# Forgetting attention, retention, gated delta rule and routed experts, final normalisation

A Trainium2 kernel in raw Bass, and a series of changes to it. Each change is traced through the code, then its result is given.

The kernel runs one layer on 512 tokens of width 1024: three token mixers share an input projection, and a two-level router then sends each token to two of 32 experts. It is written as one program per engine, with SBUF tensors placed at fixed offsets that are reused over time, eight PSUM banks, and explicit semaphores as the only order between engines. The expert part is a run-time loop, `passes`, of `n` passes with 16 units each; a unit handles a pair of experts with 64 token slots per expert. In a unit the Vector engine builds the selection and row numbers, Pool gathers rows of `h2d` into `xg`, TensorE transposes and multiplies, ScalarE and Vector evacuate the banks, and Pool scatters `oy` into `yd`. SP streams the expert weights into three slots, and after the last scatter the two results of each token are weighted, added and normalised.

## The inputs

The reference program's inputs, by name, type and shape:

~~~text
x: float32 [1, 512, 1024]
norm1_w: float32 [1, 1024]
w_in: float32 [1, 1024, 3852]
fox_forget_bias: float32 [1, 4]
gdn_conv_w: float32 [1, 4, 1536]
gdn_a_log: float32 [1, 4]
gdn_dt_bias: float32 [1, 4]
gdn_norm_w: float32 [1, 128]
w_out: float32 [1, 1024, 1024]
norm2_w: float32 [1, 1024]
router_group_w: float32 [1, 1024, 4]
router_group_b: float32 [1, 4]
router_expert_w: float32 [1, 1024, 32]
router_expert_b: float32 [1, 4, 8]
expert_w1: float32 [1, 4, 8, 1024, 256]
expert_w3: float32 [1, 4, 8, 1024, 256]
expert_w2: float32 [1, 4, 8, 256, 1024]
final_norm_w: float32 [1024]
~~~

## The kernel

This version passes the check below. Parts that the changes do not touch are left out, as marked.

~~~python
from contextlib import ExitStack
import math
import numpy as np
import concourse.bass as bass
from concourse import mybir
F32 = mybir.dt.float32
F32R = mybir.dt.float32r
I32 = mybir.dt.int32
U32 = mybir.dt.uint32
ACT = mybir.ActivationFunctionType
ALU = mybir.AluOpType
AX_X = mybir.AxisListType.X
P = 128
D = 1024
S = 512
T = S // P
KC = D // P
HK = KC // 2
NH = 4
HD = 64
GW = NH * P
EPS = 1e-6
NG = 4
EG = 8
NE = NG * EG
FF = 256
CAP = 64
PAIRS = NE // 2
NEG = -1e30
LEVELS = 6
FQ, FK, FV, FFG = 0, 256, 512, 768
RQ, RK, RV, RG = 772, 1028, 1284, 1540
GQ, GK, GV, GZ, GA, GB = 1796, 2308, 2820, 3332, 3844, 3848
WMAX = 260
GROUPS = [("n", "fv", FV, 260), ("n", "zb", GZ + 260, 260), ("n", "za", GZ, 260), ("n", "rg", RG, 256),
# ... lines 36 to 39 left out
NIN = len(GROUPS)
NOUT = 4
GR_IN = 2 * NIN
GR = GR_IN + 2 * NOUT
AFTER = {g: [] for g in range(GR_IN)}
# ... lines 45 to 56 left out
FOX = [(u // T, u % T) for u in range(NH * T)]
KSTEPS = len(FOX) + 2
PW = [S - j * P for j in range(T)]
POFF = [sum(PW[:j]) for j in range(T)]
# ... lines 61 to 118 left out
ORDER_A, ORDER_B = tensor_orders()
BANK = {}
# ... lines 121 to 123 left out
CONST = {}
# ... lines 125 to 130 left out
NCONST = _at
def constant_table():
    c = np.zeros((P, NCONST), np.float32)
    def put(name, v):
        a, n = CONST[name]
        c[:, a:a + n] = np.asarray(v, np.float32).reshape(P, n)
# ... lines 137 to 139 left out
    put("rankm", row < col)
    put("ident", row == col)
    put("strict", row < col)
    put("ones", np.ones((P, P)))
    put("negmask", np.where(col > row, NEG, 0.0))
    put("nM1", -((row % 2 == 0) & (col == row + 1)).astype(np.float32))
    lv = []
    for n in range(LEVELS):
        b = 2 << n
        lv.append(-((row // (2 * b) == col // (2 * b)) & (row % (2 * b) >= b) & (col % (2 * b) < b)).astype(np.float32))
    put("nM", np.stack(lv, 1))
    dm = []
    for h in range(NH):
        rel = np.arange(S)[None, :] - row
        dm.append(np.where(rel >= 0, np.exp(np.maximum(rel, 0) * math.log1p(-(2.0 ** (-5 - h)))), 0.0) * HD ** -0.5)
    put("dm", np.stack(dm, 1))
    lin = (np.arange(HD // 2, dtype=np.float32) / np.float32(HD // 2 - 1)).astype(np.float32)
    inv = (np.float32(1.0) / np.power(np.float32(10000.0), lin).astype(np.float32)).astype(np.float32)
    pos = (np.arange(T)[None, :] * P + row).astype(np.float32)
    ang = (pos[:, :, None] * inv[None, None, :]).astype(np.float32).astype(np.float64)
    put("cos", np.cos(ang))
    put("sin", np.sin(ang))
    put("iota", np.tile(np.arange(CAP), (P, 1)))
    put("tok1", pos + 1)
    put("thr", np.tile(np.arange(8) * CAP, (P, 1)))
    put("desc", np.tile(NE - np.arange(NE), (P, 1)))
    put("gdesc", np.tile(NG - np.arange(NG), (P, 1)))
    put("eps", np.full((P, 1), EPS))
    put("eps128", np.full((P, 1), EPS * P))
    return c
def build(nc, consts, x, n1w, w_in, foxb, convw, alog, dtb, gnw, w_out, n2w, rgw, rgb, rew, reb,
          ew1, ew3, ew2, fnw, out):
    KB = 1024
    BASE = 16512
    C0 = 0
    R1 = 17 * KB
    R2 = R1 + 32 * KB
    RM = R2 + 29 * KB
    R7 = RM + 16 * KB
    R8 = R7 + 12 * KB
    R9 = R8 + 12 * KB
    R5 = R9 + 20 * KB
    R4 = R5 + 8 * KB
    R3 = R4 + 20 * KB
    with ExitStack() as ctx:
        def at(name, shape, offset, dt=F32):
            return nc.alloc_sbuf_tensor_at(name, shape, dt, offset=BASE + offset)
        def sem(name):
            return ctx.enter_context(nc.semaphore(name))
        arena = ctx.enter_context(nc.sbuf_tensor("arena", [P, (229344 - BASE) // 4 - 16], F32))
        CT = at("CT", [P, NCONST], C0)
        def const(name, *dims):
            a, n = CONST[name]
            v = CT[:, a:a + n]
            return v if not dims else v.rearrange(dims[0], **dims[1])
        tri, ident, strict, negmask = const("tri"), const("ident"), const("strict"), const("negmask")
        ones, eps = const("ones"), const("eps")
        nM = const("nM", "p (l n) -> p l n", dict(l=LEVELS))
        dm = const("dm", "p (h n) -> p h n", dict(h=NH))
        cosT = const("cos", "p (t n) -> p t n", dict(t=T))
        sinT = const("sin", "p (t n) -> p t n", dict(t=T))
        q0 = -(-NCONST * 4 // 32) * 32
        PN1 = at("PN1", [P, KC], q0)
        PDT = at("PDT", [P, 4], q0 + 32)
        PAL = at("PAL", [P, 4], q0 + 64)
        PFB = at("PFB", [P, 4], q0 + 96)
        PRB = at("PRB", [P, NG + NE], q0 + 128)
        PCW = at("PCW", [P, 12, 4], q0 + 288)
        PGN = at("PGN", [P, P], q0 + 480)
# ... lines 209 to 234 left out
        PT = [at(f"PT{i}", [P, T, P], R9 + (16 + 2 * i) * KB) for i in range(2)]
        small = at("small", [P, 1024], R9 + 16 * KB)
        attnT = at("attnT", [P, T, NH, P], R5)
        def pair(name, slot):
            return [at(f"{name}{i}", [P, NH, P], R4 + (slot * 2 + i) * 2 * KB) for i in range(2)]
# ... lines 240 to 257 left out
        def sml(a, n):
            return small[:, a:a + n]
        GAB = sml(0, 32).rearrange("p (t n) -> p t n", t=T)
        FFT = sml(32, 16).rearrange("p (t n) -> p t n", t=T)
# ... lines 262 to 268 left out
        pb = [ctx.enter_context(nc.psum_tensor(f"bank{i}", [P, 512], F32)) for i in range(8)]
# ... lines 270 to 293 left out
        def psum(name):
            return pb[BANK[name][0]]
        def wait_full(e, name):
            b, n = BANK[name]
            e.wait_ge(full[b], n + 1)
        def release(ins, name):
            return ins.then_inc(free[BANK[name][0]], 1)
        tcol = {"v0": 8, "v1": 10, "k0": 4, "k1": 6, "q0": 0, "q1": 2}
        CONVN = {"v0": 0, "v1": 2, "k0": 4, "k1": 6, "q0": 8, "q1": 10}
        x2 = at("x2", [P, T, D], R3)
        SLOT = [113 * KB, 17 * KB, 65 * KB]
# ... lines 305 to 308 left out
        rtB = at("rtB", [P, 1024], R3 + 36 * KB)
        fnb = at("fnb", [P, D], R3 + 36 * KB)
        rw = at("rw", [P, KC, NG + NE], R3 + 40 * KB)
        assert R3 + 40 * KB + KC * (NG + NE) * 4 <= 229344 - BASE
# ... lines 313 to 318 left out
        hid = at("hid", [P, 2, P], R3 + 25 * KB)
        hidT = at("hidT", [P, 2, P], R3 + 26 * KB)
        sel = at("sel", [P, T, 2, CAP], R3 + 27 * KB)
        selw = at("selw", [P, T, 2, CAP], R3 + 29 * KB)
        emp = at("emp", [P, 1], R3 + 31 * KB)
        dst_i = [at(f"dst{i}", [P, 1], R3 + 31 * KB + 32 * (i + 1), I32) for i in range(3)]
        tok_i = [at(f"tok{i}", [P, 1], R3 + 31 * KB + 32 * (i + 4), I32) for i in range(3)]
        yt = [at(f"yt{i}", [P, 2, D], SLOT[0] + 8 * KB * i) for i in range(T)]
        jk = at("jk", [P, D], SLOT[0] + 32 * KB)
        rv4 = lambda a, n, w: (rtA if n == 0 else rtB)[:, a:a + T * w].rearrange("p (t n) -> p t n", t=T)
        Wt, rank, oh1, oh2, LG = rv4(0, 0, NE), rv4(128, 0, NE), rv4(256, 0, NE), rv4(384, 0, NE), rv4(512, 0, NG + NE)
        r1 = lambda i: rtA[:, 656 + 4 * i:660 + 4 * i]
        gm, gmx, gsum, gp, m1, m2, mm1, e2, den, gate0, gate1, ss2, r2, ssf, rf = (r1(i) for i in range(15))
        cmax = rtA[:, 720:721]
        npf = rtA[:, 721:722]
        npi = at("npi", [P, 1], R3 + 32 * KB + 4 * 736, I32)
        ml, t32, M32, ge = rv4(0, 1, NE), rv4(128, 1, NE), rv4(256, 1, NE), rv4(384, 1, NG)
        goh, gd, pen, t8 = rv4(400, 1, NG), rv4(416, 1, NG), rv4(432, 1, NG), rtB[:, 448:456]
        h2d = nc.dram_tensor("h2d", [S, D], F32, kind="Internal")
        yd = nc.dram_tensor("yd", [2 * S, D], F32, kind="Internal")
        w1v = ew1[0].rearrange("g e (p c) f -> (g e) p (c f)", c=KC)
        w3v = ew3[0].rearrange("g e (p c) f -> (g e) p (c f)", c=KC)
        w2v = ew2[0].rearrange("g e (p c) d -> (g e) p (c d)", c=2)
        outv = out[0].rearrange("(t p) d -> t p d", p=P)
        s_n2 = sem("s_n2"); ss2_done = sem("ss2_done"); h2_done = sem("h2_done"); s_h2d = sem("s_h2d")
        hT_done = sem("hT_done"); lg_done = sem("lg_done"); rexp_in = sem("rexp_in"); rexp_done = sem("rexp_done")
        m_done = sem("m_done"); route_done = sem("route_done"); s_fn = sem("s_fn")
        slots_freed = sem("slots_freed")
        w13_full = [sem(f"w13_full{i}") for i in range(3)]
        w2_full = [sem(f"w2_full{i}") for i in range(3)]
        sel_ready = sem("sel_ready"); idx_full = sem("idx_full"); idx_ready = sem("idx_ready"); gathered = sem("gathered")
        xt_full = sem("xt_full"); xt_ready = sem("xt_ready"); up_full = sem("up_full"); sa_ready = sem("sa_ready"); loop_self = sem("loop_self"); next_rank = sem("next_rank"); pool_step = sem("pool_step")
        hid_ready = sem("hid_ready"); ht_full = sem("ht_full"); ht_ready = sem("ht_ready")
        oyA = sem("oyA"); oyB = sem("oyB"); scattered = sem("scattered")
        s_y = [sem(f"s_y{t}") for t in range(T)]
        acc_done = sem("acc_done"); ssf_done = sem("ssf_done"); fin_done = sem("fin_done")
        def passes(e, unit, start=None, stop=None):
            e.wait_ge(route_done, 1)
            n = e.value_load(npi[0:1, 0:1], min_val=1, max_val=S // CAP)
            with e.Fori(0, n) as p:
                if start is not None:
                    start(p * PAIRS)
                with e.Fori(0, 5) as i:
                    for s in range(3):
                        unit(p * PAIRS + i * 3 + s, i * 3 + s, s, p * (6 if s == 0 else 5) + i, False)
                unit(p * PAIRS + 15, 15, 0, p * 6 + 5, True)
                if stop is not None:
                    stop(p)
            return n
        block = ctx.enter_context(nc.Block())
        @block.sync
        def _(sp):
            sp.dma_start(CT[:, :], consts).then_inc(s_const, 16)
            for t in range(T):
                sp.dma_start(X0[:, t, :], x[0, t * P:(t + 1) * P, :]).then_inc(s_x[t], 16)
            def granule(g):
                if g >= 3:
                    sp.wait_ge(wlo_done, g - 2)
                if g < GR_IN:
                    _, _, c0, w = GROUPS[g // 2]
                    src = w_in[0]
                else:
                    c0, w = 256 * ((g - GR_IN) // 2), 256
# ... lines 382 to 388 left out
            with nc.allow_non_contiguous_dma("small parameters"):
                npar = 0
                for dst, src in ((PN1[:, :], n1w[0].rearrange("(c p) -> p c", p=P)),
                                 (PDT[:, :], dtb[0:1, :].broadcast_to([P, 4])),
                                 (PAL[:, :], alog[0:1, :].broadcast_to([P, 4])),
                                 (PFB[:, :], foxb[0:1, :].broadcast_to([P, 4])),
                                 (PRB[:, 0:NG], rgb[0:1, :].broadcast_to([P, NG])),
                                 (PRB[:, NG:], reb.rearrange("a g e -> a (g e)").broadcast_to([P, NE])),
                                 (PGN[:, :], gnw[0:1, :].broadcast_to([P, P])),
                                 ):
                    sp.dma_start(dst, src).then_inc(s_par, 16)
# ... lines 400 to 404 left out
            for t in range(T):
                sp.dma_start(x2[:, t, :], x[0, t * P:(t + 1) * P, :]).then_inc(s_x2, 16)
            sp.dma_start(n2b[:, :], n2w[0:1, :].broadcast_to([P, D])).then_inc(s_n2, 16)
            sp.dma_start(rw[:, :, 0:NG], rgw[0].rearrange("(p c) g -> p c g", c=KC)).then_inc(s_n2, 16)
            sp.dma_start(rw[:, :, NG:], rew[0].rearrange("(p c) g -> p c g", c=KC)).then_inc(s_n2, 16)
            for g in range(GR_IN + 4, GR):
                granule(g)
            def load(U, q, s, use, last):
                sp.wait_ge(slots_freed, U + 1)
                es = bass.ds(q * 2, 2) if not isinstance(q, int) else slice(2 * q, 2 * q + 2)
                sp.dma_start(w13[s][:, :, 0, :], w1v[es].rearrange("e p n -> p e n")).then_inc(w13_full[s], 16)
                sp.dma_start(w13[s][:, :, 1, :], w3v[es].rearrange("e p n -> p e n")).then_inc(w13_full[s], 16)
                sp.dma_start(w2[s][:, :, :], w2v[es].rearrange("e p n -> p e n")).then_inc(w2_full[s], 16)
            for s in range(3):
                load(s, s, s, 0, False)
            sp.wait_ge(route_done, 1)
            sp.dma_start(fnb[:, :], fnw.rearrange("(a d) -> a d", a=1).broadcast_to([P, D])).then_inc(s_fn, 16)
            n = sp.value_load(npi[0:1, 0:1], min_val=1, max_val=S // CAP)
            with sp.Fori(0, n) as p:
# ... lines 424 to 427 left out
                with sp.If(p + 1 < n):
                    for s in range(3):
                        load(p * PAIRS + PAIRS + s, s, s, 0, False)
            sp.wait_ge(scattered, n * (PAIRS * 16))
            for t in range(T):
                sp.dma_start(yt[t][:, :, :], yd.ap().rearrange("(k t p) d -> t p k d", k=2, p=P)[t]).then_inc(s_y[t], 16)
# ... lines 434 to 438 left out
        def _(pe):
            order = {0: list(ORDER_A), 1: list(ORDER_B)}
            def begin(name):
                b, n = BANK[name]
                assert order[b // 4].pop(0) == name, name
                if n:
                    pe.wait_ge(free[b], n)
                return pb[b]
            def end(ins, name):
                ins.then_inc(full[BANK[name][0]], 1)
# ... lines 449 to 482 left out
            def four(name, f):
                ps = begin(name)
                for h in range(NH):
                    o = ps[:, h * P:(h + 1) * P]
                    m = f(h, o)
                end(m, name)
            def mm(o, l, r):
                return pe.matmul(o, l, r, start=True, stop=True)
            def task(k):
# ... lines 492 to 506 left out
                elif k[0] == "cB":
                    pe.wait_ge(cum_done, 2)
                    for h in range(NH):
                        four(("cB", h), lambda t, o: mm(o, c8[:, 4 * t + h:4 * t + h + 1].broadcast_to([P, P]), ident))
                elif k[0] == "ss":
                    for h in range(NH):
# ... lines 513 to 521 left out
                elif k[0] == "prep":
                    t = k[1]
                    tk = slice(t * P, (t + 1) * P)
                    pe.wait_ge(norm_done, 2 * NH)
                    four(("gcB", t), lambda h, o: mm(o, cum[:, 4 * t + h:4 * t + h + 1].broadcast_to([P, P]), ident))
                    four(("bB", t), lambda h, o: mm(o, beta[:, 4 * t + h:4 * t + h + 1].broadcast_to([P, P]), ident))
                    four(("KK", t), lambda h, o: mm(o, kT[:, h, tk], kT[:, h, tk]))
                    four(("QK", t), lambda h, o: mm(o, kT[:, h, tk], qT[:, h, tk]))
# ... lines 530 to 661 left out
            def indices(U):
                pe.wait_ge(sel_ready, U + 1)
                pe.wait_ge(idx_ready, U)
                for t in range(T):
                    m = pe.matmul(pb[0][:, 0:1], selw[:, t, :, :], ones[:, 0:1], start=(t == 0), stop=(t == T - 1))
                m.then_inc(idx_full, 1)
            def turn(U):
                pe.wait_ge(gathered, U * 16 + 16)
                pe.wait_ge(xt_ready, U)
                for c in range(KC):
                    m = pe.transpose(pb[1 + c // 4][:, (c % 4) * P:(c % 4 + 1) * P], xg[:, c * P:(c + 1) * P], ident)
                m.then_inc(xt_full, 1)
            def start(U0):
                indices(U0)
                turn(U0)
            def unit(U, q, s, use, last):
                if not last:
                    indices(U + 1)
                pe.wait_ge(xt_ready, U + 1)
                pe.wait_ge(w13_full[s], use * 32 + 32)
                pe.wait_ge(hid_ready, U)
                for c in range(KC):
                    for e in range(2):
                        r = slice(e * CAP, (e + 1) * CAP)
                        m = pe.matmul(pb[3][r, :], xT[:, c, r], w13[s][:, e, :, c * FF:(c + 1) * FF],
                                      start=(c == 0), stop=(c == KC - 1), skip_group_check=True)
                m.then_inc(up_full, 1)
                if not last:
                    turn(U + 1)
                pe.wait_ge(hid_ready, U + 1)
                pe.wait_ge(ht_ready, U)
                for c in range(2):
                    m = pe.transpose(pb[4][:, c * P:(c + 1) * P], hid[:, c, :], ident)
                m.then_inc(ht_full, 1)
                pe.wait_ge(ht_ready, U + 1)
                pe.wait_ge(w2_full[s], use * 16 + 16)
                pe.wait_ge(oyA, U)
                pe.wait_ge(oyB, U)
                for n in range(2):
                    for c in range(2):
                        for e in range(2):
                            r = slice(e * CAP, (e + 1) * CAP)
                            m = pe.matmul(pb[5 + n][r, :], hidT[:, c, r],
                                          w2[s][:, e, c * D + n * 512:c * D + (n + 1) * 512],
                                          start=(c == 0), stop=(c == 1), skip_group_check=True)
                m.then_inc(slots_freed, 1)
            passes(pe, unit, start)
        def weight_high(e, g):
            w = 256 if g >= GR_IN else GROUPS[g // 2][3]
            e.wait_ge(raw_full[g % 3], 16 * (g // 3 + 1))
            if g >= 2:
                e.wait_ge(gran_used, g - 1)
            e.activation(whi[g % 2][:, :, 0:w], raw[g % 3][:, :, 0:w], ACT.Copy).then_inc(whi_done, 1)
        @block.scalar
        def _(act):
            cnt = [0]
            def link(ins):
                cnt[0] += 1
                ins.then_inc(act_self, 1)
                act.wait_ge(act_self, cnt[0])
# ... lines 722 to 903 left out
            for t in range(T):
                act.wait_ge(h2_done, t + 1)
                act.dma_start(h2d.ap()[t * P:(t + 1) * P, :], h2[:, t, :]).then_inc(s_h2d, 16)
                for half in range(2):
                    name = ("hT", t, half)
# ... lines 909 to 919 left out
            def turned(U):
                act.wait_ge(xt_full, U + 1)
                act.wait_ge(up_full, U)
                act.activation(xT[:, 0:4, :], pb[1][:, :].rearrange("p (c n) -> p c n", n=P), ACT.Copy)
                act.activation(xT[:, 4:8, :], pb[2][:, :].rearrange("p (c n) -> p c n", n=P), ACT.Copy).then_inc(xt_ready, 1)
            def unit(U, q, s, use, last):
                act.wait_ge(up_full, U + 1)
                act.activation(sa[:, :], pb[3][:, 0:FF], ACT.Silu).then_inc(sa_ready, 1)
                if not last:
                    turned(U + 1)
                act.wait_ge(ht_full, U + 1)
                act.activation(hidT[:, :, :], pb[4][:, 0:2 * P].rearrange("p (c n) -> p c n", n=P), ACT.Copy).then_inc(ht_ready, 1)
                act.wait_ge(slots_freed, U + 4)
                act.wait_ge(scattered, U * 16)
                act.activation(oy[:, 512:D], pb[6][:, :], ACT.Copy).then_inc(oyB, 1)
            passes(act, unit, turned)
            for t in range(T):
                act.wait_ge(acc_done, t + 1)
# ... lines 938 to 941 left out
        def _(pool):
            cnt = [0]
            def link(ins):
                cnt[0] += 1
                ins.then_inc(pool_self, 1)
                pool.wait_ge(pool_self, cnt[0])
            def weight_low(g):
                w = 256 if g >= GR_IN else GROUPS[g // 2][3]
                pool.wait_ge(whi_done, g + 1)
                pool.tensor_tensor(wlo[g % 2][:, :, 0:w], raw[g % 3][:, :, 0:w], whi[g % 2][:, :, 0:w].bitcast(F32),
                                   ALU.subtract).then_inc(wlo_done, 1)
            def bc(m):
                return m.unsqueeze(1).broadcast_to([P, NH, P])
            weight_low(0)
            weight_low(1)
            def squares(k):
                for h in range(NH):
                    n = NH * k + h
                    pool.wait_ge(silu_done, NH + n + 1)
                    if n >= 4:
                        pool.wait_ge(norm_done, n - 3)
                    src = (kT if k == 0 else qT)[:, h, :]
                    pool.tensor_tensor(nrm[n % 4][:, :], src, src, ALU.mult).then_inc(sq_done, 1)
# ... lines 965 to 989 left out
            def rotary(r, n):
                pool.wait_ge(y_copied, n + 1)
                if n == 1:
                    pool.wait_ge(norm_done, 2 * NH)
                v = r[:, :, :].rearrange("p t (h s n) -> p t h s n", h=NH, s=2)
                t1, t2 = v[:, :, :, 0, :], v[:, :, :, 1, :]
                co = cosT.unsqueeze(2).broadcast_to([P, T, NH, 32])
                si = sinT.unsqueeze(2).broadcast_to([P, T, NH, 32])
                if n == 2:
                    pool.wait_ge(rot_done, 1)
                pool.tensor_tensor(rtmp[0][:, :, :, :], t1, co, ALU.mult)
                pool.tensor_tensor(rtmp[1][:, :, :, :], t2, si, ALU.mult)
                pool.tensor_tensor(rtmp[2][:, :, :, :], t1, si, ALU.mult)
                link(pool.tensor_tensor(rtmp[3][:, :, :, :], t2, co, ALU.mult))
                pool.tensor_tensor(t1, rtmp[0][:, :, :, :], rtmp[1][:, :, :, :], ALU.subtract)
                pool.tensor_tensor(t2, rtmp[2][:, :, :, :], rtmp[3][:, :, :, :], ALU.add).then_inc(rot_done, 1)
            for g in range(GR_IN):
                weight_low(g + 2)
                for k in AFTER[g]:
                    task(k)
            pool.wait_ge(og_done, T)
            pool.wait_ge(st_ready, T - 1)
            wait_full(pool, ("o", T - 1))
            o3 = kbg[:, :, :, :]
            pool.tensor_tensor(gsq[:, :, :, :], o3, o3, ALU.mult).then_inc(sqr_done, 1)
            pool.wait_ge(oret_done, NH)
            pool.tensor_tensor(osq[:, :, :], oret[:, :, :], oret[:, :, :], ALU.mult).then_inc(sqr_done, 1)
            for g in range(GR_IN, GR - 2):
                weight_low(g + 2)
            pool.wait_ge(s_h2d, 16 * T)
            def gather(U, s):
                pool.wait_ge(idx_ready, U + 1)
                pool.wait_ge(xt_full, U)
                pool.sem_inc(pool_step, 1)
                pool.indirect_dma_start(xg[:, :], None, h2d.ap()[:, :],
                                        bass.IndirectOffsetOnAxis(ap=tok_i[s][:, 0:1].bitcast(U32), axis=0),
                                        bounds_check=S - 1, oob_is_err=False).then_inc(gathered, 16)
            def unit(U, q, s, use, last):
                if not last:
                    gather(U + 1, (s + 1) % 3)
                pool.wait_ge(oyA, U + 1)
                pool.wait_ge(oyB, U + 1)
                pool.sem_inc(pool_step, 1)
                pool.indirect_dma_start(yd.ap()[:, :],
                                        bass.IndirectOffsetOnAxis(ap=dst_i[s][:, 0:1].bitcast(U32), axis=0),
                                        oy[:, :], None, bounds_check=2 * S - 1, oob_is_err=False).then_inc(scattered, 16)
            n = passes(pool, unit, lambda U0: gather(U0, 0))
        @block.vector
        def _(dve):
            cnt = [0]
            def link(ins):
                cnt[0] += 1
                ins.then_inc(dve_self, 1)
                dve.wait_ge(dve_self, cnt[0])
            def v4(name):
                return psum(name)[:, :].rearrange("p (h n) -> p h n", h=NH)
            dve.wait_ge(ssx_done, 1)
            link(dve.reciprocal(rx, ssx))
            for t in range(T):
                dve.tensor_scalar(X0[:, t, :], X0[:, t, :], rx[:, t:t + 1], None, ALU.mult).then_inc(xn_done, 1)
            for c in range(KC):
                name = ("xT", c)
                dve.wait_ge(hhi_done, c + 1)
                j = dve.scalar_tensor_tensor(out=hLo[:, c, :], in0=psum(name)[:, :], scalar=PN1[:, c:c + 1],
                                             in1=hHi[:, c, :].bitcast(F32), op0=ALU.mult, op1=ALU.subtract)
                release(j, name)
                dve.wait_ge(free[BANK[name][0]], BANK[name][1] + 1)
                dve.sem_inc(hlo_done, 1)
            def evac(n):
                kind, what, _, _ = GROUPS[n]
                if what not in CONVN:
                    return
                for b in range(2):
                    name = ("y", n, b)
                    i = CONVN[what] + b
                    blk = tcol[what] + b
                    dve.wait_ge(tap0_done, i + 1)
                    a = cacc[i % 2]
# ... lines 1068 to 1076 left out
            def gates():
                dve.wait_ge(y_copied, 1)
                dve.wait_ge(z_in, 1)
                dtv = PDT[:, :].unsqueeze(1).broadcast_to([P, T, 4])
                fbv = PFB[:, :].unsqueeze(1).broadcast_to([P, T, 4])
                dve.tensor_tensor(z8[:, :, 0:4], GAB[:, :, 0:4], dtv, ALU.add)
                link(dve.tensor_tensor(hv[:, :, 4:8], FFT, fbv, ALU.add))
# ... lines 1084 to 1098 left out
                t3 = lambda a: a.rearrange("p (t n) -> p t n", t=T)
                link(dve.tensor_tensor(t3(gg), sp8[:, :, 0:4], ea.unsqueeze(1).broadcast_to([P, T, 4]), ALU.mult))
                dve.tensor_scalar(t3(lf), sp8[:, :, 4:8], -1.0, None, ALU.mult)
                dve.tensor_scalar(gg, gg, -1.0, None, ALU.mult).then_inc(gates_done, 1)
            def task(k):
# ... lines 1104 to 1117 left out
                elif k[0] == "vt":
                    h = k[1]
                    wait_full(dve, k)
                    dve.wait_ge(gates_done, 1)
                    bv = beta.rearrange("p (t n) -> p t n", t=T)[:, :, h:h + 1].broadcast_to([P, T, P])
                    release(dve.tensor_tensor(vb[:, :, h, :], v4(k), bv, ALU.mult), k)
                    dve.wait_ge(free[BANK[k][0]], BANK[k][1] + 1)
# ... lines 1125 to 1132 left out
                elif k[0] == "kt":
                    for h in range(NH):
                        name = ("kt", h)
                        wait_full(dve, name)
                        f = lambda a: a.rearrange("p (t n) -> p t n", t=T)[:, :, h:h + 1].broadcast_to([P, T, P])
                        dve.tensor_tensor(kbg[:, :, h, :], v4(name), f(bgc), ALU.mult)
                        release(dve.tensor_tensor(ktail[:, :, h, :], v4(name), f(etl), ALU.mult), name)
# ... lines 1140 to 1166 left out
                elif k[0] == "lv":
                    _, pr, lv = k
                    mask = nM[:, lv, :].unsqueeze(1).broadcast_to([P, NH, P])
                    def update(name, dst, in1, op, s):
                        wait_full(dve, name)
                        release(dve.tensor_tensor(dst, v4(name), in1, op), name)
                        b, n = BANK[name]
                        dve.wait_ge(free[b], n + 1)
                        dve.sem_inc(s, 1)
# ... lines 1176 to 1261 left out
            o4 = oret[:, :, :].rearrange("p t (h n) -> p (t h) n", h=NH)
            j = dve.tensor_tensor(o4, o4, ssx4.unsqueeze(2).broadcast_to([P, 16, HD]), ALU.mult)
            j.then_inc(mix_done, 1)
            dve.wait_ge(mix_done, 2)
# ... lines 1266 to 1298 left out
            def top(src, desc, mx_, one, scratch, n):
                b = lambda a: a.unsqueeze(2).broadcast_to([P, T, n])
                link(dve.tensor_reduce(mx_, src, AX_X, ALU.max))
                link(dve.tensor_tensor(scratch, src, b(mx_), ALU.is_equal))
                link(dve.tensor_tensor(scratch, scratch, desc.unsqueeze(1).broadcast_to([P, T, n]), ALU.mult))
                link(dve.tensor_reduce(gmx, scratch, AX_X, ALU.max))
                link(dve.tensor_tensor(one, scratch, b(gmx), ALU.is_equal))
            gl, el = LG[:, :, 0:NG], LG[:, :, NG:]
            top(gl, const("gdesc"), gm, goh, ge, NG)
            dve.tensor_tensor(gd, gl, gm.unsqueeze(2).broadcast_to([P, T, NG]), ALU.subtract).then_inc(rexp_in, 1)
            link(dve.tensor_scalar(pen, goh, -1.0, -NEG, ALU.add, ALU.mult))
            e4 = lambda a: a.rearrange("p t (g e) -> p t g e", g=NG)
            for t in range(T):
                j = dve.tensor_tensor(ml[:, t, :].rearrange("p (g e) -> p g e", g=NG),
                                      el[:, t, :].rearrange("p (g e) -> p g e", g=NG),
                                      pen[:, t, :].unsqueeze(2).broadcast_to([P, NG, EG]), ALU.add)
            link(j)
            top(ml, const("desc"), m1, oh1, t32, NE)
            link(dve.scalar_tensor_tensor(out=ml, in0=oh1, scalar=3 * NEG, in1=ml, op0=ALU.mult, op1=ALU.add))
            top(ml, const("desc"), m2, oh2, t32, NE)
            dve.tensor_tensor(mm1, m2, m1, ALU.subtract).then_inc(rexp_in, 1)
            dve.tensor_tensor(M32, oh1, oh2, ALU.add).then_inc(m_done, 1)
            dve.wait_ge(m_done, 1)
            link(dve.tensor_tensor(t32, M32, const("tok1").unsqueeze(2).broadcast_to([P, T, NE]), ALU.mult))
            dve.scalar_tensor_tensor(out=Wt, in0=oh2, scalar=float(S), in1=t32, op0=ALU.mult, op1=ALU.add)
            dve.wait_ge(rexp_done, 1)
            link(dve.tensor_reduce(gsum, gd, AX_X, ALU.add))
            link(dve.reciprocal(gp, gsum))
            dve.wait_ge(rexp_done, 2)
            link(dve.tensor_scalar(den, e2, 1.0, None, ALU.add))
            link(dve.reciprocal(den, den))
            link(dve.tensor_tensor(gate0, gp, den, ALU.mult))
            dve.tensor_tensor(gate1, gate0, e2, ALU.mult)
            name = ("rank",)
            wait_full(dve, name)
            dve.tensor_copy(rank, psum(name)[:, 0:T * NE].rearrange("p (t n) -> p t n", t=T))
            link(dve.tensor_reduce(cmax, psum(name)[:, T * NE:(T + 1) * NE], AX_X, ALU.max))
            link(dve.tensor_scalar(t8, const("thr"), cmax, None, ALU.is_lt))
            link(dve.tensor_reduce(npf, t8, AX_X, ALU.add))
            dve.tensor_copy(npi[:, :], npf).then_inc(route_done, 1)
            def entries(U, q, s):
                dve.wait_ge(idx_full, U)
                ev = lambda a: a[:, :, bass.ds(q * 2, 2)] if not isinstance(q, int) else a[:, :, 2 * q:2 * q + 2]
                b = lambda a: ev(a).unsqueeze(3).broadcast_to([P, T, 2, CAP])
                it = const("iota").unsqueeze(1).broadcast_to([P, 2 * T, CAP]).rearrange("p (t e) n -> p t e n", t=T)
                link2(dve.tensor_tensor(sel[:, :, :, :], it, b(rank), ALU.is_equal), U * 3 + 1)
                dve.tensor_tensor(selw[:, :, :, :], sel[:, :, :, :], b(Wt), ALU.mult).then_inc(sel_ready, 1)
                dve.wait_ge(idx_full, U + 1)
                link2(dve.tensor_scalar(emp[:, :], pb[0][:, 0:1], 0.0, 4.0 * 2 * S, ALU.is_equal, ALU.mult), U * 3 + 2)
                link2(dve.scalar_tensor_tensor(out=dst_i[s][:, :], in0=pb[0][:, 0:1], scalar=-1.0, in1=emp[:, :],
                                               op0=ALU.add, op1=ALU.add), U * 3 + 3)
                dve.tensor_scalar(tok_i[s][:, :], dst_i[s][:, :], S - 1, None, ALU.bitwise_and).then_inc(idx_ready, 1)
            def link2(ins, n):
                ins.then_inc(loop_self, 1)
                dve.wait_ge(loop_self, n)
            def unit(U, q, s, use, last):
                if not last:
                    entries(U + 1, q + 1, (s + 1) % 3)
                dve.wait_ge(sa_ready, U + 1)
                dve.wait_ge(ht_full, U)
                v = lambda a: a.rearrange("q (p c) -> q p c", c=2)
                dve.tensor_tensor(hid[:, :, :].rearrange("q c p -> q p c"), v(sa[:, :]), v(pb[3][:, FF:2 * FF]),
                                  ALU.mult).then_inc(hid_ready, 1)
                dve.wait_ge(slots_freed, U + 4)
                dve.wait_ge(scattered, U * 16)
                dve.tensor_copy(oy[:, 0:512], pb[5][:, :]).then_inc(oyA, 1)
            def stop(p):
                dve.tensor_scalar(rank, rank, -float(CAP), None, ALU.add).then_inc(next_rank, 1)
                dve.wait_ge(next_rank, p + 1)
            dve.wait_ge(s_h2d, 16 * T)
            passes(dve, unit, lambda U0: entries(U0, 0, 0), stop)
            dve.wait_ge(s_fn, 16)
            for t in range(T):
                dve.wait_ge(s_y[t], 16)
                link(dve.scalar_tensor_tensor(out=x2[:, t, :], in0=yt[t][:, 0, :], scalar=gate0[:, t:t + 1],
                                              in1=x2[:, t, :], op0=ALU.mult, op1=ALU.add))
                dve.scalar_tensor_tensor(out=yt[t][:, 0, :], in0=yt[t][:, 1, :], scalar=gate1[:, t:t + 1],
                                         in1=x2[:, t, :], op0=ALU.mult, op1=ALU.add).then_inc(acc_done, 1)
            for t in range(T):
                dve.wait_ge(ssf_done, 2 * t + 2)
                link(dve.reciprocal(rf[:, t:t + 1], ssf[:, t:t + 1]))
                dve.scalar_tensor_tensor(out=x2[:, t, :], in0=yt[t][:, 0, :], scalar=rf[:, t:t + 1], in1=fnb[:, :],
                                         op0=ALU.mult, op1=ALU.mult).then_inc(fin_done, 1)
_INS = ["x", "norm1_w", "w_in", "fox_forget_bias", "gdn_conv_w", "gdn_a_log", "gdn_dt_bias", "gdn_norm_w", "w_out",
        "norm2_w", "router_group_w", "router_group_b", "router_expert_w", "router_expert_b",
        "expert_w1", "expert_w3", "expert_w2", "final_norm_w"]
_OUTS = [((1, S, D), "float32")]
def kernel(**inputs):
    import numpy as _np
    import concourse.bacc as _bacc
    from concourse import mybir as _mybir
    from concourse.bass_utils import run_bass_kernel_spmd as _run
    nc = _bacc.Bacc("TRN2", target_bir_lowering=False, num_devices=1)
    table = constant_table()
    arrays = {"const_dram": table}
    args = [nc.dram_tensor("const_dram", table.shape, _mybir.dt.from_np(table.dtype), kind="ExternalInput").ap()]
    for name in _INS:
        a = _np.ascontiguousarray(inputs[name])
        arrays[f"in_{name}_dram"] = a
        args.append(nc.dram_tensor(f"in_{name}_dram", a.shape, _mybir.dt.from_np(a.dtype), kind="ExternalInput").ap())
    for i, (shape, dtype) in enumerate(_OUTS):
        dt = _mybir.dt.from_np(_np.dtype(dtype))
        args.append(nc.dram_tensor(f"out_{i}_dram", shape, dt, kind="ExternalOutput").ap())
# ... lines 1402 to 1405 left out
~~~

## The check

Each version is built for the chip and then run in the instruction-level simulator with its race detector on. The run must end, and the outputs must be finite and agree with the reference within bounds. A version can fail by a data race (a PSUM bank conflict among them), a semaphore race, a deadlock, NaN or inf, wrong values, a read of memory that it has not written, or a refusal by the build. The simulator fills memory that was never written with NaN and refuses most reads of bytes that still belong to an earlier tile.

## Change 1, to the kernel above

~~~diff
--- before.py
+++ after.py
@@ -347,7 +347,7 @@
         w13_full = [sem(f"w13_full{i}") for i in range(3)]
         w2_full = [sem(f"w2_full{i}") for i in range(3)]
         sel_ready = sem("sel_ready"); idx_full = sem("idx_full"); idx_ready = sem("idx_ready"); gathered = sem("gathered")
-        xt_full = sem("xt_full"); xt_ready = sem("xt_ready"); up_full = sem("up_full"); sa_ready = sem("sa_ready"); loop_self = sem("loop_self"); next_rank = sem("next_rank"); pool_step = sem("pool_step")
+        xt_full = sem("xt_full"); xt_ready = sem("xt_ready"); up_full = sem("up_full"); sa_ready = sem("sa_ready"); loop_self = sem("loop_self"); next_rank = sem("next_rank")
         hid_ready = sem("hid_ready"); ht_full = sem("ht_full"); ht_ready = sem("ht_ready")
         oyA = sem("oyA"); oyB = sem("oyB"); scattered = sem("scattered")
         s_y = [sem(f"s_y{t}") for t in range(T)]
@@ -1020,7 +1020,6 @@
             def gather(U, s):
                 pool.wait_ge(idx_ready, U + 1)
                 pool.wait_ge(xt_full, U)
-                pool.sem_inc(pool_step, 1)
                 pool.indirect_dma_start(xg[:, :], None, h2d.ap()[:, :],
                                         bass.IndirectOffsetOnAxis(ap=tok_i[s][:, 0:1].bitcast(U32), axis=0),
                                         bounds_check=S - 1, oob_is_err=False).then_inc(gathered, 16)
@@ -1029,7 +1028,6 @@
                     gather(U + 1, (s + 1) % 3)
                 pool.wait_ge(oyA, U + 1)
                 pool.wait_ge(oyB, U + 1)
-                pool.sem_inc(pool_step, 1)
                 pool.indirect_dma_start(yd.ap()[:, :],
                                         bass.IndirectOffsetOnAxis(ap=dst_i[s][:, 0:1].bitcast(U32), axis=0),
                                         oy[:, :], None, bounds_check=2 * S - 1, oob_is_err=False).then_inc(scattered, 16)
~~~

The change removes the semaphore `pool_step` and the two `pool.sem_inc(pool_step, 1)` calls that stood between the waits and the indirect DMAs in the Pool engine's `gather` and `unit`. Two things are to be checked: whether no wait anywhere in the kernel depends on `pool_step`, and whether each indirect DMA still starts only after the waits on `idx_ready`, `xt_full`, `oyA` and `oyB` written before it.

`pool.sem_inc(pool_step, 1)` stands once in `gather` and once in `unit`, so a pass of 16 units raises the semaphore 32 times. No printed wait names it, and an increment holds no engine by itself. The engines that use the two DMAs count other semaphores: TensorE reads `xg` after `pe.wait_ge(gathered, U * 16 + 16)`, the writers of `oy` use `wait_ge(scattered, U * 16)`, and SP waits for `n * (PAIRS * 16)`. These counts come from the DMAs' own `.then_inc`, which stay.

In `gather` the two waits now stand directly before the DMA. The Trainium skill's DMA page says that a semaphore wait happens on the issuing sequencer before dispatch, so no increment is needed between them. `idx_ready` at `U + 1` comes from the instruction that writes `tok_i[s]`, after `dst_i[s]` was completed through `link2`. `xt_full` at `U` means that unit `U - 1` has been transposed out of `xg`. `oyA` and `oyB` gain one per unit, so `U + 1` means that columns 0 to 511 and 512 to 1023 of `oy` are filled before the scatter.

Verdict: it passes the check.

Result: the version passed the check.

## Change 2, to the kernel above

~~~diff
--- before.py
+++ after.py
@@ -1027,13 +1027,15 @@
             def unit(U, q, s, use, last):
                 if not last:
                     gather(U + 1, (s + 1) % 3)
-                pool.wait_ge(oyA, U + 1)
-                pool.wait_ge(oyB, U + 1)
+                pool.wait_ge(oyA, U + 2)
+                pool.wait_ge(oyB, U + 2)
                 pool.sem_inc(pool_step, 1)
                 pool.indirect_dma_start(yd.ap()[:, :],
                                         bass.IndirectOffsetOnAxis(ap=dst_i[s][:, 0:1].bitcast(U32), axis=0),
                                         oy[:, :], None, bounds_check=2 * S - 1, oob_is_err=False).then_inc(scattered, 16)
-            n = passes(pool, unit, lambda U0: gather(U0, 0))
+            pool.wait_ge(route_done, 1)
+            pool.dma_start(fnb[:, :], fnw.rearrange("(a d) -> a d", a=1).broadcast_to([P, D])).then_inc(scattered, 16)
+            passes(pool, unit, lambda U0: gather(U0, 0))
         @block.vector
         def _(dve):
             cnt = [0]
~~~

The change raises the Pool engine's waits on `oyA` and `oyB` from `U + 1` to `U + 2` and adds a Pool DMA into `fnb` that increments `scattered` by 16. Two things are to be checked: whether `oyA` and `oyB` reach `U + 2` for every unit, the last included, and whether each wait on `scattered` still covers the scatters it must follow.

Vector's copy into `oy[:, 0:512]` adds one to `oyA` per unit, and ScalarE's copy adds one to `oyB`. The units of `n` passes give 16n, while Pool's last unit, U = 16n - 1, now waits for 16n + 1. That wait can never be met.

The writers of `oy` wait for `scattered` at `U * 16`. The added DMA supplies 16 without a scatter, so for unit 1 that wait no longer shows that unit 0 has been scattered.

Both faults lie inside `passes`; an earlier one lies in the new DMA's destination. SP executes `sp.wait_ge(route_done, 1)` and loads `fnb[:, :]`, signalling `s_fn`. Pool executes `pool.wait_ge(route_done, 1)` and writes the same `fnb[:, :]`. Pool waits for no `s_fn`, and both DMAs are released by the same event, on two queues. The skill's DMA page states that only a waited completion semaphore orders DMAs. The two writes of `fnb` therefore race, and Pool issues its one before its first gather. Both carry `fnw`, so this overlap alone would leave a chip's bytes right.

Verdict: it fails with a data race.

Result: the version failed with a data race.

~~~text
RaceCondition: Single-core race (core 0)
WRITE(fnb_125) without proper synchronization with prior op WRITE(fnb_125) that updates s_fn to 16, but this WRITE only waited on s_fn >= 0. Both are SDMA packets (numbered per (queue, engine) ring, over the whole run, in the order their producers registered them): prior is packets on HWDGE queue of SP (qSPDynamicHW) engines 0,1,2,3,4,5,6,7,8,9,10,11,12,13,14,15 (#70 on engine 0); current is packets on SWDGE queue 0 (qPoolDynamic) engines 0,1,2,3,4,5,6,7,8,9,10,11,12,13,14,15 (#0 on engine 0): different DMA queues, and nothing but a waited semaphore orders packets across queues. Remedy: wait t [cut]
[cut]
~~~

## Change 3, to the kernel above

~~~diff
--- before.py
+++ after.py
@@ -1335,15 +1335,17 @@
             link(dve.tensor_reduce(cmax, psum(name)[:, T * NE:(T + 1) * NE], AX_X, ALU.max))
             link(dve.tensor_scalar(t8, const("thr"), cmax, None, ALU.is_lt))
             link(dve.tensor_reduce(npf, t8, AX_X, ALU.add))
+            for one_ahead in (idx_full, idx_ready, xt_full, xt_ready, up_full, hid_ready, ht_full, ht_ready, oyA, oyB):
+                dve.sem_inc(one_ahead, 1)
             dve.tensor_copy(npi[:, :], npf).then_inc(route_done, 1)
             def entries(U, q, s):
-                dve.wait_ge(idx_full, U)
+                dve.wait_ge(idx_full, U + 1)
                 ev = lambda a: a[:, :, bass.ds(q * 2, 2)] if not isinstance(q, int) else a[:, :, 2 * q:2 * q + 2]
                 b = lambda a: ev(a).unsqueeze(3).broadcast_to([P, T, 2, CAP])
                 it = const("iota").unsqueeze(1).broadcast_to([P, 2 * T, CAP]).rearrange("p (t e) n -> p t e n", t=T)
                 link2(dve.tensor_tensor(sel[:, :, :, :], it, b(rank), ALU.is_equal), U * 3 + 1)
                 dve.tensor_tensor(selw[:, :, :, :], sel[:, :, :, :], b(Wt), ALU.mult).then_inc(sel_ready, 1)
-                dve.wait_ge(idx_full, U + 1)
+                dve.wait_ge(idx_full, U + 2)
                 link2(dve.tensor_scalar(emp[:, :], pb[0][:, 0:1], 0.0, 4.0 * 2 * S, ALU.is_equal, ALU.mult), U * 3 + 2)
                 link2(dve.scalar_tensor_tensor(out=dst_i[s][:, :], in0=pb[0][:, 0:1], scalar=-1.0, in1=emp[:, :],
                                                op0=ALU.add, op1=ALU.add), U * 3 + 3)
~~~

The change has the Vector engine increment ten loop semaphores once before `route_done` and raises the two waits on `idx_full` in `entries` by one. Two things are to be checked: whether every wait on the ten semaphores still holds its engine until the data or buffer it guards is ready, and whether each added increment is ordered against the increments that other engines make on the same semaphore.

The ten semaphores stand at 1 when `passes` begins, and only the waits on `idx_full` were raised. Pool's first call is `gather(U0, 0)`, with U = 0. It waits for `idx_ready` at `U + 1` = 1, which the added increment has already supplied, and for `xt_full` at 0. The earlier wait on `s_h2d` concerns the rows, not their numbers. Pool therefore issues the gather that reads `tok_i[0]`. Vector's `entries(0)` must first form `sel` and `selw`, wait until TensorE's four matmuls bring `idx_full` to 2, and compute `emp` and `dst_i[0]`. Only then does it write `tok_i[0]`. The gather reads bytes that this tile has not written.

ScalarE's `act.wait_ge(xt_full, U + 1)` is also met early, before `pb[1]` and `pb[2]` are transposed into. TensorE's `turn(0)` touches those banks only after `gathered` reaches 16, which needs this gather, so the read of `tok_i[0]` is met first.

The increments themselves precede `route_done` in Vector's program, and `passes` makes each engine that calls it wait for it, so their order is fixed.

Verdict: it reads memory that it has not written, or goes out of bounds.

Result: the version read memory that it had not written, or went out of bounds.

~~~text
RuntimeError: Attempt to read data for sbuf tensor tok0_145 (id: 103) accessed memory that's potentially conflicting with
  - h2_121 (line 186, 
~~~
